# A change to a kernel

A Trainium2 kernel in Tile. Each change is traced through the code before it is run; then its result is given, and at the end why.

## The inputs

From the reference program:

~~~python
D_MODEL = 2048
BATCH = 1
SEQ = 512
DEPTH = 1
N_META = 16
SB_HEADS = 8
SB_HEAD_DIM = D_MODEL // 16
SB_WIDTH = SB_HEADS * SB_HEAD_DIM
POOL_WINDOWS = (2, 4, 8, 16)
POOL_GROUPS = len(POOL_WINDOWS)
POOL_WIDTH = D_MODEL // 2
POOL_GROUP_DIM = POOL_WIDTH // POOL_GROUPS
Q_BLOCK = 128
RMS_EPS = 1e-6
IN_SIZES = (SB_WIDTH, SB_WIDTH, SB_WIDTH, SB_WIDTH, POOL_WIDTH, POOL_WIDTH, D_MODEL, D_MODEL)
IN_COLS = sum(IN_SIZES)
DEPTH_2 = 2
MIX_WIDTH = D_MODEL
EPS = 1e-6
BLOCK = 128
NEG = -1e30
SWA_WIDTH = MIX_WIDTH // 2
SWA_HEAD_DIM = 64
SWA_Q_HEADS = SWA_WIDTH // SWA_HEAD_DIM
SWA_KV_HEADS = 2
SWA_GROUP = SWA_Q_HEADS // SWA_KV_HEADS
WINDOW = 128
MLA_WIDTH = MIX_WIDTH - SWA_WIDTH
MLA_V_DIM = 128
MLA_HEADS = MLA_WIDTH // MLA_V_DIM
MLA_NOPE_DIM = 128
MLA_ROPE_DIM = 64
MLA_QK_DIM = MLA_NOPE_DIM + MLA_ROPE_DIM
Q_LORA_RANK = 384
KV_LORA_RANK = 256
ROPE_THETA = 10000.0
A_Q = SWA_Q_HEADS * SWA_HEAD_DIM
A_KV = SWA_KV_HEADS * SWA_HEAD_DIM
A_GATE = SWA_WIDTH
def setup_inputs(seed=0):
    out = dict(first_inputs(seed))
    for name, value in second_inputs(seed + 1).items():
        if name != "x":
            out[name + "_2"] = value
    return out
def setup_inputs(seed=0):
    import zlib
    import numpy as np
    out = dict(_drawn_inputs(seed))
    spreads = {}
    factors = {'meta_tokens': 2.995,
     'norm_gain': 5.166,
     'attn_norm_g_2': 7.321,
     'swa_sinks_2': 29.784,
     'q_a_norm_g_2': 8.0,
     'kv_a_norm_g_2': 8.0,
     'final_norm_g_2': 8.096}
    for name, (base, spread) in spreads.items():
        noise = np.random.default_rng([zlib.crc32(name.encode()), seed]).standard_normal(out[name].shape)
        drawn = base * np.exp(spread * noise) if base else spread * noise
        out[name] = __import__('jax').numpy.asarray(drawn.astype(out[name].dtype))
    for name, factor in factors.items():
        out[name] = (out[name] * factor).astype(out[name].dtype)
    return out
~~~

## The kernel

This version passes the check below. Parts that the changes do not touch are left out, as marked.

~~~python
import numpy as np
import concourse.bass as bass
import concourse.tile as tile
from concourse import mybir
F32 = mybir.dt.float32
F32R = mybir.dt.float32r
AF = mybir.ActivationFunctionType
ALU = mybir.AluOpType
AX = mybir.AxisListType
PSUM = bass.MemoryType.PSUM
DRAM = bass.MemoryType.DRAM
P = 128
D = 2048
KT = D // P
S = 512
# ... lines 16 to 33 stand in the diff
ZW = [512, 400, 272, 144, 16]
ZN = [128, 128, 128, 128, 16]
def mmcost(n):
    return max(108.0, 216.0 * n / 512)
class Unit:
    def __init__(self, chunks, body):
# ... lines 40 to 49 stand in the diff
class K:
    def __init__(self, nc, tc, ins, out):
        self.nc, self.tc, self.i, self.out = nc, tc, ins, out
        self.clock = 0.0
        self.gens = []
        self.side_live = 0
        self.hold = None
        self.held = []
    def U(self, name, dt=F32):
        return self.up.tile([P, UW], dt, tag="u", name=name)
    def UR(self, name):
        return self.U(name, F32R)
    def small(self, name):
        return self.smp.tile([P, 4], F32, tag="sm", name=name)
    def bank(self, name):
        return self.pp.tile([P, 512], F32, tag="b", name=name)
# ... lines 66 to 68 left out
    def done(self, n=1):
        self.side_live -= n
    def start(self, gen, ready=0.0):
        g = [gen, self.clock + ready, 0, False]
        self.gens.append(g)
        return g
    def advance(self, g):
        try:
            cost, delay, need = next(g[0])
# ... lines 78 to 89 left out
    def need(self, *gs):
        for g in gs:
            while not g[3]:
                if self.side_live + g[2] > SIDE_BANKS:
                    others = [x for x in self.gens if x is not g]
                    self.advance(others[0])
                else:
                    self.advance(g)
    def run(self, plan):
        plan = self.expand(plan)
        self.jobs = []
        for u in plan:
            if isinstance(u, Unit):
# ... lines 103 to 110 stand in the diff
                for cost in u.body():
                    self.clock += cost
                    self.poll()
            else:
                u()
        self.need(*list(self.gens))
    def fetch(self, n):
        while self.di < min(n, len(self.jobs)):
            j = self.jobs[self.di]
            if j.load is not None:
                if self.raw >= STAGE_BUFS:
                    break
                self.raw += 1
                t = j.tile = self.wp.tile([P, CH], F32, tag="ws", bufs=STAGE_BUFS, name="ws")
                cuts = [0, 256, j.w] if self.di == 0 else [0, j.w]
# ... lines 126 to 146 stand in the diff
                t3 = t[:, :w].rearrange("p (k c) -> p k c", c=64)
                self.nc.scalar.copy(h3[:, :, :64], t3)
                self.nc.vector.tensor_tensor(h3[:, :, 64:], t3, h3[:, :, :64].bitcast(F32), ALU.subtract)
                l = None
            else:
                l = self.wp.tile([P, CH], F32R, tag="wl", bufs=L_BUFS, name="wl")
                cuts = [0, 256, w] if self.si == 0 else [0, w]
                for a, b in zip(cuts, cuts[1:]):
                    self.nc.scalar.copy(h[:, a:b], t[:, a:b])
                    self.nc.vector.tensor_tensor(l[:, a:b], t[:, a:b], h[:, a:b].bitcast(F32), ALU.subtract)
# ... lines 157 to 166 stand in the diff
        w = self.split_w.pop(self.ci)
        self.ci += 1
        return w
    def expand(self, plan):
        out, left, mid = [], [], []
# ... lines 172 to 244 stand in the diff
        (ah, al), (bh, bl) = a, b
        mm = self.nc.tensor.matmul
        mm(out, ah, bh, start=start, stop=False, skip_group_check=skip)
        mm(out, ah, bl, start=False, stop=False, skip_group_check=skip)
        mm(out, al, bh, start=False, stop=stop, skip_group_check=skip)
    def low(self, l, src, h, eng=None):
        (eng or self.nc.vector).tensor_tensor(l, src, h.bitcast(F32), ALU.subtract)
    def split(self, h, l, src, eng=None):
        self.nc.scalar.copy(h, src)
        self.low(l, src, h, eng)
# ... lines 255 to 270 stand in the diff
            if sum(len(x) if isinstance(x, list) else 1 for _, x in self.held) >= 6:
                self.release()
        else:
            f(b)
    def release(self):
        self.need(self.hold)
# ... lines 277 to 280 left out
    def unit(self, src, rhs, evac, ntok=S, lo=0, kts=None, pre=None):
        nk = src.shape[-1] // P
        kts = kts or list(range(nk))
        chunks = [src[:, c:min(c + CH, nk * P)] for c in range(0, nk * P, CH)]
        def body():
            if pre:
                pre()
            if ntok <= 512:
                b = self.bank("pm")
                outs = [(b[:, :ntok], lo, lo + ntok)]
            else:
                h = ntok // 2
                b = [self.bank("pm"), self.bank("pm2")]
                outs = [(b[0][:, :h], lo, lo + h), (b[1][:, :h], lo + h, lo + ntok)]
# ... lines 295 to 299 left out
    def pair_unit(self, srcs, rhs, evacs, lo=0, kts=list(range(KT))):
# ... lines 301 to 320 left out
    def colsum(self, accs, n, name, ones=None):
# ... lines 322 to 324 left out
        for a, b in pcs:
            ps = self.side_bank(name)
# ... lines 327 to 330 left out
    def rms_gen(self, acc, n, nfeat, out, delay=8000, fast=False):
        ones = None
        if not fast:
            yield 0, delay, 0
            acc, ones = self.halves(acc, n), self.trir[:, P:]
# ... lines 336 to 338 left out
        for ps, a, b in self.colsum(acc, n, "pms", ones):
# ... lines 340 to 352 left out
    def sigmoid_of(self, p, n=S):
        nc = self.nc
        e = self.U("sg")
        nc.vector.tensor_scalar(e[:, :n], p, -80.0, None, ALU.max)
        nc.scalar.activation(e[:, :n], e[:, :n], AF.Exp, scale=-1.0)
        nc.scalar.activation(e[:, :n], e[:, :n], AF.Ln, bias=1.0)
        nc.scalar.activation(e[:, :n], e[:, :n], AF.Exp, scale=-1.0)
        return e
    def build(self):
        nc, tc, i = self.nc, self.tc, self.i
        with tc.tile_pool(name="cst", bufs=1) as cp, tc.tile_pool(name="wp", bufs=1, reuse_waits="tile") as self.wp, \
                tc.tile_pool(name="up", bufs=U_BUFS, reuse_waits="tile") as self.up, \
                tc.tile_pool(name="smp", bufs=16, reuse_waits="tile") as self.smp, \
                tc.tile_pool(name="pp", bufs=8, space=PSUM, reuse_waits="tile") as self.pp, \
# ... lines 367 to 384 stand in the diff
                self.layer(plan, l)
            self.run(plan)
    def vcol(self, base, n):
        return self.vec[:, base + n:base + n + 1]
    def block1(self, plan):
        nc, i = self.nc, self.i
        self.X = [None] * KT
        st = {}
        def load():
            acc = [self.U("acc0"), self.U("acc1")]
            xts = {}
            for n, kt in enumerate(EVEN_ODD):
                if n in (1, 8, 12):
                    self.fetch((1, 8, 12).index(n) + 1)
                xt = xts[kt] = self.U("xt")
                nc.sync.dma_start(xt[:, :NT], i["xT"][kt])
                if n == 0:
                    nc.sync.dma_start(self.vec, i["vec"])
            done = []
            def scale_x():
                kt = EVEN_ODD[len(done)]
                done.append(kt)
# ... lines 407 to 414 stand in the diff
                self.ahead(n + 1)
# ... lines 416 to 576 stand in the diff
            def f():
                for j in ([0, 1] if n == 0 else [n + 1] if n + 1 < KT else []):
                    sm[base + j] = self.U("sm")
                    nc.sync.dma_start(sm[base + j][:, :S], self.smd[base + j])
            return f
        def ev_ya(n):
            def f(b):
# ... lines 584 to 597 stand in the diff
                if n == 0:
                    self.oa.clear()
                t, mg = self.U("yp"), merged[n]
                nc.vector.tensor_tensor(t[:, :S], b, sm.pop(KT + n)[:, :S], ALU.mult)
                nc.vector.tensor_tensor(t[:, :S], t[:, :S], mg[:, :S], ALU.add)
                h, l = self.UR("mh"), self.UR("ml")
                self.split(h[:, :S], l[:, :S], t[:, :S])
                ms.append((h, l))
                merged[n] = None
# ... lines 607 to 609 left out
        acc = {}
        def ev_out(n):
            def f(b):
# ... lines 613 to 623 left out
                for a, t in ((0, hs), (1, fg)):
                    sq = self.U("sq")
# ... lines 626 to 631 left out
            def f():
                xres[n] = self.U("xr")
                nc.sync.dma_start(xres[n][:, :S], i["xT"][n][:, META:])
# ... lines 635 to 641 left out
    def rms_both(self, acc):
        nc = self.nc
        yield 0, 6000, 0
        hs = [self.halves(acc[n], S) for n in range(2)]
        yield 0, 3000, 2
        ms, m2, r2 = self.U("ms"), self.U("m2"), self.U("r2")
        for a, o, e in ((hs[0], ms, EPS), (hs[1], m2, None)):
            for ps, lo, hi in self.colsum(a, S, "pms", self.trir[:, P:]):
                if e:
                    nc.vector.tensor_scalar(o[:, :S], ps, -1.0 / D, e, ALU.mult, ALU.add)
# ... lines 652 to 657 stand in the diff
        nc.vector.tensor_scalar(m2[:, :S], m2[:, :S], EPS, None, ALU.add)
        yield from self.rsqrt(m2, r2, S)
        nc.vector.tensor_tensor(self.rsb[:, :S], r2[:, :S], self.rs1, ALU.mult)
        acc.clear()
    def stick(self, d):
        nc = self.nc
# ... lines 664 to 673 stand in the diff
        v4 = self.v4[d["n"] % 2]
        nc.scalar.copy(v4[:, 0], p4[:16, :P])
        self.low(v4[:, 1], p4[:16, :P], v4[:, 0])
        del v
        self.done(2)
        yield 5 * 109, 3000, 1
        z, sp, am, cum, spf, spa, af = {}, {}, {}, {}, {}, {}, {}
        rest = [self.UR("sph"), self.UR("spl")], [self.UR("ah"), self.UR("al")], [self.UR("ch"), self.UR("cl")]
        off = {2: 0, 3: 272, 4: 416}
# ... lines 683 to 690 left out
        def scores(b):
            nb, w, c0 = ZN[b], ZW[b], ZC0[b]
            z[b] = self.side_bank("z")
            o = z[b][:nb, :w]
            ks, qs = slice(b * P, b * P + nb), slice(c0, S)
# ... lines 696 to 717 left out
        def later(b):
# ... lines 719 to 745 left out
        for ops, need in (
            (((Z, 4), (Z, 3)), 1),
            (((soft, 4), (soft, 3), (Z, 2)), 1),
            (((halves, 4), (halves, 3), (soft, 2), (Z, 1)), 0),
            (((later, 3), (halves, 2), (soft, 1)), 0),
            (((later, 2), (halves, 1), (W, 4), (W, 3)), 1),
# ... lines 752 to 766 left out
        rest[2].clear()
        o = self.side_bank("o")
        c = 0
        for n, (x, y) in enumerate(((0, 0), (0, 1), (1, 0))):
            for b in range(5):
                vv = v4[:, x] if b == 4 else (vh, vl)[x][:, b * P:b * P + P]
                mm(o[:, ZC0[b]:S], vv, am[b][y], start=n == 0 and b == 0, stop=n == 2 and b == 4, skip_group_check=True)
                c += mmcost(ZW[b])
        t = self.U("of")
# ... lines 776 to 784 stand in the diff
        w2 = i["w_in_2"][l]
        st = {}
        def rs_ready():
# ... lines 788 to 798 stand in the diff
            st["K"] = []
            for kv in range(2):
                hh, ll = self.UR("khh"), self.UR("kll")
                src = t[64 * kv:64 * kv + 64, :S]
                own, oth = slice(64 * kv, 64 * kv + 64), slice(64 - 64 * kv, 128 - 64 * kv)
                nc.scalar.copy(hh[own, :S], src)
                nc.scalar.copy(hh[oth, :S], src)
                self.low(ll[own, :S], src, hh[own, :S])
                self.low(ll[oth, :S], src, hh[own, :S])
# ... lines 808 to 810 left out
        def va_gen(t):
            yield 0, 8000, 1
            ps = self.side_bank("pvt")
            for n in range(4):
                nc.tensor.transpose(ps[:, n * P:n * P + P], t[:, n * P:n * P + P], self.ident)
            p3 = ps.rearrange("p (a c) -> p a c", a=4)
            st["V"] = []
            for kv in range(2):
                h = self.UR("vh")
                h3 = h[:, :S].rearrange("p (a c) -> p a c", a=4)
                src = p3[:, :, 64 * kv:64 * kv + 64]
# ... lines 822 to 826 left out
        def stack(t):
            sa, sb = self.UR("sa"), self.UR("sb")
            nc.scalar.copy(sa[:64, :S], t[:64, :S])
            nc.scalar.copy(sb[64:, :S], t[64:, :S])
            self.low(sa[64:, :S], t[:64, :S], sa[:64, :S])
            self.low(sb[:64, :S], t[64:, :S], sb[64:, :S])
            return sa, sb
        qs = {}
# ... lines 835 to 841 stand in the diff
            e = self.sigmoid_of(p[:, :S])
            nc.gpsimd.tensor_tensor(gs[:, :S], p[:, :S], e[:, :S], ALU.mult)
            return gs
        def ev_ga(n):
            def f(b):
                self.need(st["gv"])
                self.swa_last = self.start(self.swa(l, n, qs.pop(n), gate(b), st["K"][n // 4], st["V"][n // 4], ya), 3000)
            return f
        def constants(**which):
            def f():
                for name, c in which.items():
                    t = self.U("lc")
                    nc.sync.dma_start(t[:, :S], i["lay"][:, c:c + S])
                    setattr(self, name, t)
            return f
        plan.append(self.pair_unit([w2[8], w2[9]], X, [ev_ka, ev_va]))
        plan.append(constants(dist=L_D))
# ... lines 859 to 864 left out
        def ev_c(key, n, last):
            def f(b):
                t = scaled(b, "cf")
                if n == 0:
                    accs[key] = self.U("cacc")
                sq = self.U("sq")
                nc.scalar.activation(sq[:, :S], t[:, :S], AF.Square)
                self.addto(accs[key], sq, S, n == 0)
                cf[key].append(t)
                if last:
                    st["g" + key] = self.start(norm_c(key))
# ... lines 876 to 902 left out
        def kr_unit():
            src = i["w_kr"][l]
            chunks = [(src[:, :512],), (src[:, 512:],)]
            def body():
                b = self.bank("pm")
                for c in range(2):
                    w = self.chunk()[0]
                    for n in range(8):
                        for p in range(2):
                            mm = nc.tensor.matmul
# ... lines 913 to 928 left out
        plan.append(constants(cos=L_COS, sin=L_SIN))
# ... lines 930 to 936 left out
            def f(b):
                gb[n] = gate(b)
# ... lines 939 to 945 left out
            def f(b):
                nc.scalar.copy(hh[:, :S], b)
                self.low(ll[:, :S], b, hh[:, :S])
# ... lines 949 to 1004 left out
        part = {}
        def ev_wa(n):
            def f(b):
                xr = xres.pop(n)
                part[n] = self.U("part")
                nc.vector.tensor_tensor(part[n][:, :S], b, xr[:, :S], ALU.add)
# ... lines 1011 to 1013 left out
            def f():
                for j in ([0, 1] if n == 0 else [n + 1] if n + 1 < KT else []):
                    xr = xres[j] = self.U("xr")
                    nc.sync.dma_start(xr[:, :S], self.xs[l][j])
                    if l == 0:
                        nc.gpsimd.tensor_tensor(xr[:, :S], xr[:, :S], self.rs1, ALU.mult)
# ... lines 1020 to 1039 left out
        acc = {}
# ... lines 1041 to 1064 left out
        H = S // 2
# ... lines 1066 to 1128 left out
        mm = nc.tensor.matmul
        ps, pr = {}, {}
# ... lines 1131 to 1164 left out
        S2 = None
# ... lines 1166 to 1188 left out
        y, h, lo = self.U("yf"), self.UR("yh"), self.UR("yl")
# ... lines 1190 to 1208 left out
        mm = nc.tensor.matmul
# ... lines 1210 to 1282 left out
        y, h, lo = self.U("yf"), self.UR("yh"), self.UR("yl")
# ... lines 1284 to 1300 left out
    a["w_in"] = even_odd(coltiles(v["w_in"][0], 80))
# ... lines 1302 to 1306 left out
    full = np.concatenate([w2[:, :, :2944], w2[:, :, 3008:]], axis=2)
# ... lines 1308 to 1346 left out
def kernel(**inputs):
# ... lines 1348 to 1351 left out
    ins = {n: nc.dram_tensor(n, t.shape, mybir.dt.from_np(t.dtype), kind="ExternalInput").ap() for n, t in arrays.items()}
# ... lines 1353 to 1358 left out
~~~

## The check

Each version is built for the chip and then run in the instruction-level simulator with its race detector on. The run must end, and the outputs must be finite and agree with the reference within bounds. A version can fail by a data race, a semaphore race, a deadlock, NaN or inf, wrong values, a read of memory that it has not written, or a refusal by the build. The simulator fills memory that was never written with NaN and refuses most reads of bytes that still belong to an earlier tile. Tile gives a tile its slot at its first write; tiles of one tag take their slots in the order in which the code first writes them, while other ready work may be reordered; a deadlock over slots is found when the kernel is built.

## Change 1, to the kernel above

~~~diff
--- before.py
+++ after.py
@@ -16,18 +16,18 @@
 META = 16
 NT = S + META
 EPS = 1e-6
-UW = NT
 CH = 1024
 STAGE_BUFS = 5
-H_BUFS = 4
-L_BUFS = 4
-AHEAD = 3
-U_BUFS = 75
+H_BUFS = 3
+L_BUFS = 3
+AHEAD = 2
+U_BUFS = 79
 HALF = META + S // 2
+UW = 2 * HALF
 EVEN_ODD = [*range(0, KT, 2), *range(1, KT, 2)]
-SIDE_BANKS = 5
+SIDE_BANKS = 4
 STEP = 2500
-C_ID, C_TRI, C_MASK, C_END = 0, 128, 256, 384
+C_ID, C_MASK, C_TRI, C_END = 0, 128, 256, 384
 L_COS, L_SIN, L_D, L_END = 0, 512, 1024, 1536
 V_NG, V_FG, V_G0, V_G1, V_FG2, V_PS, V_QA, V_KV, V_SK, V_END = 0, 16, 32, 48, 64, 80, 88, 94, 98, 130
 ZC0 = [0, 112, 240, 368, 496]
@@ -40,10 +40,14 @@
         self.chunks = chunks
         self.body = body
 class Job:
-    def __init__(self, load=None, src=None, acc=None, last=True, half=False):
-        self.load, self.src, self.acc, self.last, self.half = load, src, acc, last, half
+    def __init__(self, load=None, src=None, frees=(), half=False):
+        self.load, self.src, self.frees, self.half = load, src or self, frees, half
+        self.after = self.later = ()
         self.tile = None
-        self.w = (load if load is not None else acc).shape[-1]
+        self.w = load.shape[-1] if load is not None else src.w
+class Flush:
+    def __init__(self, unit):
+        self.unit = unit
 class Group:
     def __init__(self, blocks, X, evacs, cols, meta=0):
         self.b, self.X, self.evacs, self.cols, self.meta = blocks, X, evacs, cols, meta
@@ -103,8 +107,10 @@
                 for c in u.chunks:
                     if not isinstance(c, Job):
                         c = Job(load=c[0], half=True) if isinstance(c, tuple) else Job(load=c)
+                        c.frees = (c,)
                     self.jobs.append(c)
-        self.ci = self.si = self.di = self.ai = self.raw = 0
+        self.ci = self.si = self.di = self.raw = 0
+        self.late = ()
         self.split_w = {}
         for u in plan:
             if isinstance(u, Unit):
@@ -126,21 +132,14 @@
                 for a, b in zip(cuts, cuts[1:]):
                     self.nc.sync.dma_start(t[:, a:b], j.load[:, a:b])
             self.di += 1
-    def add(self, n):
-        while self.ai < min(n, self.di):
-            j = self.jobs[self.ai]
-            if j.acc is not None:
-                if j.src is not None:
-                    j.tile = j.src.tile
-                self.nc.gpsimd.dma_start(j.tile[:, :j.w], j.acc, accum_op=ALU.add)
-            self.ai += 1
     def ahead(self, n):
         n = min(n, len(self.jobs))
         while self.si < n:
-            self.fetch(self.si + 1)
-            self.add(self.si + 1)
             j = self.jobs[self.si]
-            t, w = j.tile, j.w
+            late = self.late
+            self.late = j.later
+            self.fetch(self.si + 1 + 2 * bool(j.after or late))
+            t, w = j.src.tile, j.w
             h = self.wp.tile([P, CH], F32R, tag="wh", bufs=H_BUFS, name="wh")
             if j.half:
                 h3 = h.rearrange("p (k c) -> p k c", c=P)
@@ -157,10 +156,12 @@
                     if self.si == 0 and a == 0:
                         self.first()
             self.split_w[self.si] = (h, l)
-            if j.last:
-                self.raw -= 1
+            self.raw -= len(j.frees)
+            for x, y in j.after:
+                self.nc.vector.tensor_tensor(x.tile[:, :w], x.tile[:, :w], y.tile[:, :w], ALU.add)
+            for x, y in late:
+                self.nc.gpsimd.dma_start(x.tile[:, :w], y, accum_op=ALU.add)
             self.si += 1
-            self.add(self.si + 2)
     def chunk(self):
         self.ahead(self.ci + 1 + AHEAD)
         self.fetch(self.si + STAGE_BUFS)
@@ -172,73 +173,85 @@
         for n, u in enumerate(plan):
             if isinstance(u, Group):
                 p1, p2, q5, p3, p6, p7, q4 = self.products(u)
-                l7, l4 = left or ([], [])
-                out += [p1, *l7, *mid, p2, q5, *l4, p3, p6]
-                left, mid = [[p7], [q4]], []
-            elif left and isinstance(u, Unit) and n + 1 < len(plan) and isinstance(plan[n + 1], Group):
+                x3, x7, x4 = [[x] for x in left] or ([], [], [])
+                out += [p1, *x3, *x7, *mid, p2, q5, *x4, p6]
+                left, mid = [p3, p7, q4], []
+            elif isinstance(u, Flush):
+                p3, p7, q4 = left
+                out += [p3, p7, u.unit, q4]
+                left = []
+            elif left and isinstance(u, Unit):
                 mid.append(u)
-            elif left:
-                out += left[0] + [u] + left[1] if isinstance(u, Unit) else left[0] + left[1] + [u]
-                left = []
             else:
                 out.append(u)
-        return out + [x for l in left for x in l]
+        return out
     def products(self, g):
         nc = self.nc
         b11, b21, b12, b22 = g.b
         st = {}
         lo, mid, hi = g.cols
         lom = lo - g.meta
-        job = {"p1": Job(load=b11, last=False), "p2": Job(load=b21), "p3": Job(load=b22), "p7": Job(load=b12, acc=b22)}
-        job["q5"] = Job(src=job["p1"], acc=b12, last=False)
-        job["p6"] = Job(src=job["p1"], acc=b22, last=False)
-        job["q4"] = Job(src=job["p1"], acc=b21)
+        p1, p2, p6, p3 = Job(load=b11), Job(load=b21), Job(load=b22), Job(load=b12)
+        q5, p7, q4 = Job(src=p1), Job(src=p3, frees=(p3,)), Job(src=p1, frees=(p1,))
+        p2.frees = (p2,)
+        p3.frees = (p6,)
+        p6.src, p3.src = p1, p6
+        p1.later = ((p1, b12),)
+        q5.after = ((p1, p6),)
+        p6.later = ((p3, b22), (p1, b21))
+        job = {"p1": p1, "p2": p2, "p3": p3, "q5": q5, "p6": p6, "p7": p7, "q4": q4}
         def product(key, op, region, first, after):
-            cols = slice(lom if key in ("p1", "p2", "p3", "p6") else lo, mid)
+            c0, c1 = (mid, hi) if op in ("A22", "S1", "S3") else (lom if key in ("p1", "p2", "p3", "p6") else lo, mid)
             def body():
-                w = self.chunk()
+                wh, wl = self.chunk()
                 if first:
-                    st[region] = self.bank("pm")
-                o = st[region][:, cols.start - lom:mid - lom]
+                    st[region] = self.bank("g" + region)
+                o = st[region][:, c0 - lom:c1 - lom] if c0 < mid else st[region][:, lo - lom:mid - lom]
                 mm = nc.tensor.matmul
-                wh, wl = w
                 nj = len(g.X)
-                for n in range(nj):
-                    xh, xl = g.X[n][op]
-                    src = slice(mid, hi) if op in ("A22", "S1", "S3") else cols
-                    xh, xl = xh[:, src], xl[:, src]
-                    sl = slice(n * P, n * P + P)
-                    mm(o, wh[:, sl], xh, start=first and n == 0, stop=False, skip_group_check=True)
-                    mm(o, wh[:, sl], xl, start=False, stop=False, skip_group_check=True)
-                    mm(o, wl[:, sl], xh, start=False, stop=n == nj - 1, skip_group_check=True)
-                    if n % 2:
-                        yield 6 * 118
+                for part in range(2):
+                    for n in range(nj):
+                        xh, xl, oh, ol = g.X[n][op]
+                        xh, xl = xh[:, oh + c0:oh + c1], xl[:, ol + c0:ol + c1]
+                        sl = slice(n * P, n * P + P)
+                        if part == 0:
+                            mm(o, wh[:, sl], xh, start=first and n == 0, stop=False, skip_group_check=True)
+                            mm(o, wh[:, sl], xl, start=False, stop=False, skip_group_check=True)
+                        else:
+                            mm(o, wl[:, sl], xh, start=False, stop=n == nj - 1, skip_group_check=True)
+                        if n % 4 == 3 or part == 0 and n % 2:
+                            yield 4 * 118
                 after(st[region])
             return Unit([job[key]], body)
-        wide, half = slice(0, mid - lom), slice(lo - lom, mid - lom)
+        wide = slice(0, mid - lom)
         one, two = slice(lom, mid), slice(mid, hi)
-        first_half = slice(lo, mid)
+        main = slice(lo - lom, mid - lom)
         def after1(a):
-            st["s"], st["v"], st["y0"], st["y1"] = self.U("s15"), self.U("vw"), self.U("y0"), self.U("y1")
-            nc.scalar.copy(st["s"][:, one], a[:, wide])
+            st["y0"], st["y1"] = self.U("y0"), self.U("y1")
+            nc.scalar.copy(st["y0"][:, two], a[:, main])
+            if g.meta:
+                nc.scalar.copy(st["y0"][:, hi:hi + g.meta], a[:, :g.meta])
         def after2(a):
             nc.scalar.copy(st["y0"][:, one], a[:, wide])
         def after5(c):
-            nc.scalar.copy(st["s"][:, two], c[:, half])
+            nc.vector.tensor_tensor(st["y1"][:, two], c[:, main], st["y0"][:, two], ALU.subtract)
         def after6(b):
-            v = st["v"]
-            nc.vector.tensor_tensor(v[:, one], b[:, wide], st["s"][:, one], ALU.add)
-            nc.vector.tensor_tensor(st["y1"][:, one], st["c"][:, wide], v[:, one], ALU.subtract)
+            y = st["y1"]
+            nc.vector.tensor_tensor(y[:, lo:mid], b[:, main], st["y0"][:, two], ALU.add)
+            if g.meta:
+                nc.vector.tensor_tensor(y[:, lom:lo], b[:, :g.meta], st["y0"][:, hi:hi + g.meta], ALU.add)
+        def after3(c):
+            v = st["y1"][:, one]
+            nc.vector.tensor_tensor(v, c[:, wide], v, ALU.subtract)
         def after7(b):
-            v, s = st["v"], st["s"]
-            nc.vector.tensor_tensor(v[:, two], b[:, half], s[:, first_half], ALU.add)
-            nc.vector.tensor_tensor(st["y1"][:, two], s[:, two], v[:, two], ALU.subtract)
+            w = st["y1"][:, two]
+            nc.vector.tensor_tensor(w, w, b[:, main], ALU.subtract)
             g.evacs[1](st["y1"])
         def after4(b):
-            nc.vector.tensor_tensor(st["y0"][:, two], b[:, half], st["s"][:, first_half], ALU.add)
+            nc.vector.tensor_tensor(st["y0"][:, two], b[:, main], st["y0"][:, two], ALU.add)
             g.evacs[0](st["y0"])
         return (product("p1", "A11", "a", True, after1), product("p2", "A12", "a", False, after2),
-                product("q5", "S1", "c", True, after5), product("p3", "S4", "c", False, lambda c: None),
+                product("q5", "S1", "c", True, after5), product("p3", "S4", "c", False, after3),
                 product("p6", "S2", "b", True, after6), product("p7", "S3", "b", False, after7),
                 product("q4", "A22", "b", False, after4))
     def mm3(self, out, a, b, start, stop, skip=False):
@@ -255,16 +268,27 @@
     def gemm(self, chunk, kts, rhs, outs, first, last, off=0, m=P, stride=None):
         st = stride or m
         wh, wl = chunk
+        mixed = self.ci < 4
         for n, kt in enumerate(kts):
             sl = slice(off + n * st, off + n * st + m)
-            xh, xl = rhs[kt]
+            xh, xl = rhs[kt][:2]
             a, z = first and n == 0, last and n == len(kts) - 1
             mm = self.nc.tensor.matmul
             for w, x, s, e in ((wh, xh, a, False), (wh, xl, False, False), (wl, xh, False, z)):
+                if w is wl and not mixed:
+                    continue
                 for ps, lo, hi in outs:
                     mm(ps, w[:, sl], x[:, lo:hi], start=s, stop=e)
             if n % 2 == 1 or n == len(kts) - 1:
-                yield (2 if n % 2 else 1) * 3 * sum(mmcost(hi - lo) for _, lo, hi in outs)
+                yield (2 if n % 2 else 1) * (3 if mixed else 2) * sum(mmcost(hi - lo) for _, lo, hi in outs)
+        if mixed:
+            return
+        for n, kt in enumerate(kts):
+            sl = slice(off + n * st, off + n * st + m)
+            for ps, lo, hi in outs:
+                mm(ps, wl[:, sl], rhs[kt][0][:, lo:hi], start=False, stop=last and n == len(kts) - 1)
+            if n % 4 == 3 or n == len(kts) - 1:
+                yield (n % 4 + 1) * sum(mmcost(hi - lo) for _, lo, hi in outs)
     def evacuate(self, f, b):
         if self.hold is not None and not self.hold[3]:
             self.held.append((f, b))
@@ -367,18 +391,18 @@
                 tc.tile_pool(name="dp", bufs=1, space=DRAM) as self.dp, tc.manual_schedule():
             nc.scalar.preload_act_table_set("natural_log_exp_and_others")
             self.vec = cp.tile([P, V_END], F32, name="vec")
-            self.cst = cp.tile([P, C_END], F32, name="cst")
+            self.cst = cp.tile([P, C_TRI], F32, name="cst")
             self.ident = self.cst[:, C_ID:C_ID + P]
             self.maskneg = self.cst[:, C_MASK:C_MASK + P]
             self.ones = cp.tile([P, P], F32, name="ones")
             nc.vector.memset(self.ones, 1.0)
             self.trir = cp.tile([P, 2 * P], F32R, name="trir")
             self.rsb = cp.tile([P, NT], F32, name="rsb")
-            self.rsq = cp.tile([P, S], F32, name="rsq")
-            self.rs1 = cp.tile([P, S], F32, name="rs1")
             self.v4 = [cp.tile([16, 2, P], F32R, name=f"v4_{n}") for n in range(2)]
             self.xs = [self.dp.tile([KT, P, S], F32, name=f"xs{n}") for n in range(2)]
             self.smd = self.dp.tile([2 * KT, P, S], F32, name="smd")
+            self.oad = [self.dp.tile([8, P, S], F32, name=f"oad{n}") for n in range(2)]
+            self.opd = [self.dp.tile([8, P, S], F32, name=f"opd{n}") for n in range(2)]
             plan = []
             self.block1(plan)
             for l in range(2):
@@ -407,8 +431,8 @@
                 xt = xts[kt]
                 h, l = self.UR("xh"), self.UR("xl")
                 g = self.vcol(V_NG, kt)
-                nc.scalar.activation(h, xt, AF.Copy, scale=g)
-                nc.vector.scalar_tensor_tensor(l, xt, g, h.bitcast(F32), ALU.mult, ALU.subtract)
+                nc.scalar.activation(h[:, :NT], xt[:, :NT], AF.Copy, scale=g)
+                nc.vector.scalar_tensor_tensor(l[:, :NT], xt[:, :NT], g, h[:, :NT].bitcast(F32), ALU.mult, ALU.subtract)
                 self.X[kt] = (h, l)
             self.first = scale_x
             for n in range(3):
@@ -416,161 +440,219 @@
                 while len(done) < (8, 12, KT)[n]:
                     scale_x()
             def sums():
-                nc.sync.dma_start(self.cst, i["cst"])
+                tri = self.U("tri")
+                nc.sync.dma_start(self.cst, i["cst"][:, :C_TRI])
+                nc.sync.dma_start(tri[:, :P], i["cst"][:, C_TRI:])
                 for kt in range(KT):
                     sq = self.U("sq")
-                    nc.scalar.activation(sq, xts[kt], AF.Square)
+                    nc.scalar.activation(sq[:, :NT], xts[kt][:, :NT], AF.Square)
                     a, e = acc[kt % 2], (nc.gpsimd, nc.vector)[kt % 2]
                     if kt < 2:
-                        e.tensor_copy(a, sq)
+                        e.tensor_copy(a[:, :NT], sq[:, :NT])
                     else:
-                        e.tensor_tensor(a, a, sq, ALU.add)
+                        e.tensor_tensor(a[:, :NT], a[:, :NT], sq[:, :NT], ALU.add)
                     if kt % 2:
                         yield 0, 1000, 0
                 st["build"] = self.start(build(xts))
-                nc.scalar.copy(self.trir[:, :P], self.cst[:, C_TRI:C_TRI + P])
+                nc.scalar.copy(self.trir[:, :P], tri[:, :P])
                 nc.vector.tensor_scalar(self.trir[:, P:], self.ones, -1.0, None, ALU.mult)
                 yield from self.rms_gen(acc, NT, D, self.rsb, 5000, True)
-                nc.vector.tensor_scalar(self.rsq, self.rsb[:, META:], P ** -0.5, None, ALU.mult)
             self.hold = self.start(sums(), 15000)
         def build(xts):
             for j in range(KT // 2):
                 x0, x1 = xts[2 * j], xts[2 * j + 1]
                 for n, x in ((0, x0), (1, x1)):
                     nc.scalar.activation(x[:, :NT], x[:, :NT], AF.Copy, scale=self.vcol(V_NG, 2 * j + n))
-                yield 0, 900, 0
+                yield 0, 600, 0
                 a, b = self.U("sa"), self.U("sb")
                 nc.vector.tensor_tensor(a[:, HALF:NT], x0[:, HALF:NT], x1[:, HALF:NT], ALU.subtract)
                 nc.gpsimd.tensor_tensor(b[:, HALF:NT], x0[:, META:HALF], x0[:, HALF:NT], ALU.subtract)
                 nc.vector.tensor_scalar(a[:, :META], x0[:, :META], -1.0, None, ALU.mult)
                 nc.vector.tensor_tensor(a[:, META:HALF], a[:, HALF:NT], x0[:, META:HALF], ALU.subtract)
                 nc.vector.tensor_tensor(b[:, :HALF], x1[:, :HALF], a[:, :HALF], ALU.add)
-                yield 0, 1500, 0
-                r = []
-                for t in (a, b):
-                    h, l = self.UR("sh"), self.UR("sl")
-                    self.split(h, l, t)
-                    r.append((h, l))
+                yield 0, 900, 0
+                h, l = self.UR("sh"), self.UR("sl")
+                self.split(h[:, :NT], l[:, :NT], a[:, :NT])
+                s4 = self.UR("s4")
+                self.split(s4[:, :HALF], s4[:, HALF:], b[:, :HALF])
+                b3.append(b)
                 X0, X1 = self.X[2 * j], self.X[2 * j + 1]
-                self.XS.append({"A11": X0, "A12": X1, "A22": X1, "S1": r[0], "S2": r[0], "S3": r[1], "S4": r[1]})
-                yield 0, 2000, 0
+                own = lambda x: (*x, 0, 0)
+                self.XS.append({"A11": own(X0), "A12": own(X1), "A22": own(X1), "S1": (h, l, 0, 0), "S2": (h, l, 0, 0),
+                                "S3": own(X0), "S4": (s4, s4, 0, HALF)})
+                yield 0, 900, 0
+        def build3():
+            self.need(st["build"])
+            for j, b in enumerate(b3):
+                h, l = self.X[2 * j]
+                c = slice(HALF, NT)
+                self.split(h[:, c], l[:, c], b[:, c])
+            self.X.clear()
         X = self.X
         XS = self.XS = []
+        b3 = []
         hd = [dict() for _ in range(8)]
-        self.oa, self.op = [], []
+        self.oa, self.op = [None] * 8, [None] * 8
         def wt(n):
             return i["w_in"][n]
+        def rs_mult(y, c=1.0, lo=META):
+            nc.vector.scalar_tensor_tensor(y[:, lo:NT], y[:, lo:NT], c, self.rsb[:, lo:NT], ALU.mult, ALU.mult)
+        def gate_gen(y, done):
+            yield 0, 0, 0
+            e, p = self.U("sg"), y[:, META:NT]
+            nc.vector.tensor_scalar(e[:, :S], p, -80.0, None, ALU.max)
+            yield 0, 1500, 0
+            nc.scalar.activation(e[:, :S], e[:, :S], AF.Exp, scale=-1.0)
+            yield 0, 500, 0
+            nc.scalar.activation(e[:, :S], e[:, :S], AF.Ln, bias=1.0)
+            yield 0, 500, 0
+            nc.scalar.activation(e[:, :S], e[:, :S], AF.Exp, scale=-1.0)
+            yield 0, 1500, 0
+            nc.gpsimd.tensor_tensor(e[:, :S], p, e[:, :S], ALU.mult)
+            done(e)
         def ev_gate(d, key):
-            def f(b):
-                p, gs = self.U("p"), self.U("gs")
-                nc.vector.tensor_tensor(p[:, :S], b, self.rsb[:, META:], ALU.mult)
-                e = self.sigmoid_of(p[:, :S])
-                nc.gpsimd.tensor_tensor(gs[:, :S], p[:, :S], e[:, :S], ALU.mult)
-                d[key] = gs
-            return f
+            def f(y):
+                rs_mult(y)
+                d["g", key] = self.start(gate_gen(y, lambda e: d.__setitem__(key, e)), 1500)
+            return f
+        def split_gen(y, lo, done, eng=None):
+            yield 0, 0, 0
+            h, l = self.UR("eh"), self.UR("el")
+            nc.scalar.copy(h[:, :NT - lo], y[:, lo:NT])
+            yield 0, 1000, 0
+            self.low(l[:, :NT - lo], y[:, lo:NT], h[:, :NT - lo], eng)
+            done((h, l))
         def ev_q(d):
-            def f(b):
-                q, h, l = self.U("q"), self.UR("qh"), self.UR("ql")
-                nc.vector.tensor_tensor(q[:, :S], b, self.rsq, ALU.mult)
-                self.split(h[:, :S], l[:, :S], q[:, :S])
-                d["q"] = (h, l)
-            return f
-        def full(b, name):
-            t = self.U(name)
-            if not isinstance(b, list):
-                nc.vector.tensor_tensor(t[:, :NT], b[:, :NT], self.rsb[:, :NT], ALU.mult)
-                return t
-            h = NT // 2
-            for n in range(2):
-                nc.vector.tensor_tensor(t[:, n * h:n * h + h], b[n][:, :h], self.rsb[:, n * h:n * h + h], ALU.mult)
-            return t
+            def f(y):
+                rs_mult(y, P ** -0.5)
+                d["gq"] = self.start(split_gen(y, META, lambda r: d.__setitem__("q", r)), 1500)
+            return f
         def ev_k(d):
-            def f(b):
-                t, h, l = full(b, "k"), self.UR("kh"), self.UR("kl")
-                self.split(h, l, t, nc.gpsimd)
-                d["k"] = (h, l)
-                d["gen"] = self.start(self.stick(d))
+            def f(y):
+                rs_mult(y, 1.0, 0)
+                def done(r):
+                    d["k"] = r
+                    self.need(d["gq"])
+                    d["gen"] = self.start(self.stick(d))
+                self.start(split_gen(y, 0, done, nc.gpsimd), 1500)
             return f
         def ev_v(d):
-            def f(b):
-                d["v"] = full(b, "v")
-            return f
-        def group(n0, evacs, meta=0):
-            blocks = [i["w_in"][n][:, c:c + CH] for n in (n0, n0 + 1) for c in (0, CH)]
+            def f(y):
+                rs_mult(y, 1.0, 0)
+                d["v"] = y
+            return f
+        def group(n0, n1, evacs, meta=0):
+            blocks = [i["w_in"][n][:, c:c + CH] for n in (n0, n1) for c in (0, CH)]
             return Group(blocks, XS, evacs, (META, HALF, NT), meta)
         def sig(n, p):
-            e = self.sigmoid_of(p)
+            self.start(sig_gen(n, p), 1500)
+        def sig_gen(n, p):
+            yield 0, 0, 0
+            e = self.U("sg")
+            nc.vector.tensor_scalar(e[:, :S], p, -80.0, None, ALU.max)
+            yield 0, 1500, 0
+            nc.scalar.activation(e[:, :S], e[:, :S], AF.Exp, scale=-1.0)
+            yield 0, 500, 0
+            nc.scalar.activation(e[:, :S], e[:, :S], AF.Ln, bias=1.0)
+            yield 0, 500, 0
+            nc.scalar.activation(e[:, :S], e[:, :S], AF.Exp, scale=-1.0)
             nc.sync.dma_start(self.smd[n], e[:, :S])
         def ev_m(n):
             def f(b):
                 p = self.U("p")
-                nc.vector.tensor_tensor(p[:, :S], b, self.rsb[:, META:], ALU.mult)
+                nc.vector.tensor_tensor(p[:, :S], b, self.rsb[:, META:NT], ALU.mult)
                 sig(n, p[:, :S])
             return f
         def sv_m(n):
             def f(y):
-                nc.vector.tensor_tensor(y[:, META:], y[:, META:], self.rsb[:, META:], ALU.mult)
-                sig(n, y[:, META:])
+                rs_mult(y)
+                sig(n, y[:, META:NT])
             return f
         us, gps, ug = {}, {}, {}
         def ev_u(t):
-            def f(b):
-                u = full(b, "uf")
-                g = t // 2
-                w = 2 << g
-                cur, k = u, 1
-                while k < w:
-                    nx = self.U("win")
-                    lo = META - w + 2 * k
-                    nc.gpsimd.tensor_tensor(nx[:, lo:], cur[:, lo:], cur[:, lo - k:NT - k], ALU.add)
-                    cur, k = nx, 2 * k
-                def rest():
-                    yield 0, 1300 * (g + 1) + 500, 0
-                    pl = self.U("pl")
-                    nc.vector.scalar_tensor_tensor(pl[:, :S], cur[:, META:], 1.0 / w, u[:, META:], ALU.mult, ALU.subtract)
-                    h, l = self.UR("plh"), self.UR("pll")
-                    self.split(h[:, :S], l[:, :S], pl[:, :S])
-                    us[t] = (h, l)
-                ug[t] = self.start(rest())
-            return f
+            def f(u):
+                rs_mult(u, 1.0, 0)
+                ug[t] = self.start(pool_gen(t, u), 1500)
+            return f
+        def pool_gen(t, u):
+            yield 0, 0, 0
+            g = t // 2
+            w = 2 << g
+            cur, k = u, 1
+            while k < w:
+                nx = self.U("win")
+                lo = META - w + 2 * k
+                nc.gpsimd.tensor_tensor(nx[:, lo:NT], cur[:, lo:NT], cur[:, lo - k:NT - k], ALU.add)
+                cur, k = nx, 2 * k
+                yield 0, 1400, 0
+            pl = self.U("pl")
+            nc.vector.scalar_tensor_tensor(pl[:, :S], cur[:, META:NT], 1.0 / w, u[:, META:NT], ALU.mult, ALU.subtract)
+            yield 0, 1000, 0
+            h, l = self.UR("plh"), self.UR("pll")
+            nc.scalar.copy(h[:, :S], pl[:, :S])
+            yield 0, 1000, 0
+            self.low(l[:, :S], pl[:, :S], h[:, :S])
+            us[t] = (h, l)
+        def spill_gen(t, src, dst):
+            yield 0, 0, 0
+            h, l = self.UR("sph"), self.UR("spl")
+            nc.scalar.copy(h[:, :S], src[:, :S])
+            nc.sync.dma_start(dst[0][t], h[:, :S].bitcast(F32))
+            yield 0, 1000, 0
+            self.low(l[:, :S], src[:, :S], h[:, :S])
+            nc.sync.dma_start(dst[1][t], l[:, :S].bitcast(F32))
         def mix(g):
             chunks = [i["w_pl"][g]]
             def body():
                 w = self.chunk()
-                self.need(ug.pop(2 * g), ug.pop(2 * g + 1))
+                self.need(ug.pop(2 * g), ug.pop(2 * g + 1), gps["g", 2 * g], gps["g", 2 * g + 1])
                 rhs = [us.pop(2 * g), us.pop(2 * g + 1)]
                 for e in range(2):
                     b = self.bank("pm")
                     yield from self.gemm(w, [0, 1], rhs, [(b, 0, S)], True, True, off=e * P, stride=2 * P)
                     t = 2 * g + e
-                    o, h, l = self.U("opf"), self.UR("oph"), self.UR("opl")
+                    o = self.U("opf")
                     nc.vector.scalar_tensor_tensor(o[:, :S], b, self.vcol(V_PS, t), gps.pop(t)[:, :S], ALU.mult, ALU.mult)
-                    self.split(h[:, :S], l[:, :S], o[:, :S])
-                    self.op.append((h, l))
+                    self.start(spill_gen(t, o, self.opd), 1500)
             return Unit(chunks, body)
-        NP = 6
+        def reload(dst, src, ts):
+            def f():
+                for t in ts:
+                    h, l = dst[t] = self.UR("rh"), self.UR("rl")
+                    nc.sync.dma_start(h[:, :S].bitcast(F32), src[0][t])
+                    nc.sync.dma_start(l[:, :S].bitcast(F32), src[1][t])
+            return f
+        self.spill_gen = spill_gen
+        NP = 8
         plan.append(load)
         plan.append(self.pair_unit([wt(48), wt(49)], X, [ev_m(0), ev_m(1)], lo=META, kts=EVEN_ODD))
         for n in range(2, NP):
             plan.append(self.unit(wt(48 + n), X, ev_m(n), lo=META, kts=EVEN_ODD))
-        plan.append(lambda: self.need(st["build"]))
-        for n in range(NP, 2 * KT, 2):
-            plan.append(group(48 + n, (sv_m(n), sv_m(n + 1))))
-        plan.append(XS.clear)
+        plan.append(build3)
+        def gate_group(n):
+            return [group(48 + n, 49 + n, (sv_m(n), sv_m(n + 1)))]
+        ms_ = iter(range(NP, 2 * KT, 2))
+        rest = []
+        for g in range(4):
+            a, b = 2 * g, 2 * g + 1
+            rest.append([group(32 + a, 33 + a, (ev_u(a), ev_u(b)), META)])
+            rest.append(gate_group(next(ms_)))
+            rest.append([group(40 + a, 41 + a, (ev_gate(gps, a), ev_gate(gps, b)))])
+            rest.append(gate_group(next(ms_)))
+            rest.append(gate_group(next(ms_)) + ([mix(g)] if g < 3 else []))
         for h in range(8):
             d = hd[h]
             d["n"] = h
-            plan.append(self.unit(wt(24 + h), X, ev_gate(d, "gs"), lo=META, kts=EVEN_ODD))
-            plan.append(self.unit(wt(h), X, ev_q(d), lo=META, kts=EVEN_ODD))
-            plan.append(self.unit(wt(16 + h), X, ev_v(d), ntok=NT, kts=EVEN_ODD))
-            plan.append(self.unit(wt(8 + h), X, ev_k(d), ntok=NT, kts=EVEN_ODD))
-        for g in range(4):
-            for t in (2 * g, 2 * g + 1):
-                plan.append(self.unit(wt(32 + t), X, ev_u(t), ntok=NT, kts=EVEN_ODD))
-            if g:
-                plan.append(mix(g - 1))
-            for t in (2 * g, 2 * g + 1):
-                plan.append(self.unit(wt(40 + t), X, ev_gate(gps, t), lo=META, kts=EVEN_ODD))
+            plan.append(group(h, 24 + h, (ev_q(d), ev_gate(d, "gs"))))
+            plan.append(group(8 + h, 16 + h, (ev_k(d), ev_v(d)), META))
+            for x in rest[h * 5 // 2:(h + 1) * 5 // 2]:
+                plan += x
+        def attention_done():
+            self.need(*list(self.gens))
+            reload(self.oa, self.oad, range(8))()
+        plan.append(Flush(mix(3)))
+        plan.append(XS.clear)
+        plan.append(attention_done)
         merged = [None] * KT
         sm = {}
         def pre_s(base, n):
@@ -584,14 +666,10 @@
                 merged[n] = self.U("mg")
                 nc.vector.tensor_tensor(merged[n][:, :S], b, sm.pop(n)[:, :S], ALU.mult)
             return f
-        def attention_done():
-            self.need(*list(self.gens))
-        plan.append(attention_done)
         for n in range(KT):
             plan.append(self.unit(i["w_au"][n], self.oa, ev_ya(n), pre=pre_s(0, n)))
-            if n == 3:
-                plan.append(mix(3))
-        plan.append(X.clear)
+            if n in (3, 7):
+                plan.append(reload(self.op, self.opd, range(n - 3, n + 1)))
         ms = []
         def ev_yp(n):
             def f(b):
@@ -652,6 +730,7 @@
                 else:
                     nc.vector.tensor_scalar(o[:, :S], ps, -1.0 / D, None, ALU.mult)
                 self.done()
+        self.rs1 = self.U("rs1")[:, :S]
         yield from self.rsqrt(ms, self.rs1, S, 4 * mmcost(S))
         nc.vector.tensor_tensor(m2[:, :S], m2[:, :S], self.rs1, ALU.mult)
         nc.vector.tensor_tensor(m2[:, :S], m2[:, :S], self.rs1, ALU.mult)
@@ -664,10 +743,11 @@
         mm = nc.tensor.matmul
         q, k, v = d.pop("q"), d.pop("k"), d.pop("v")
         yield 0, 3000, 2
+        self.need(d["g", "gs"])
         ps, p4 = self.side_bank("pv"), self.side_bank("pv4")
         for b in range(4):
             nc.tensor.transpose(ps[:, b * P:b * P + P], v[:, b * P:b * P + P], self.ident)
-        nc.tensor.transpose(p4[:16, :P], v[:, 4 * P:], self.ident)
+        nc.tensor.transpose(p4[:16, :P], v[:, 4 * P:NT], self.ident)
         vh, vl = self.UR("vh"), self.UR("vl")
         nc.scalar.copy(vh[:, :S], ps)
         self.low(vl[:, :S], ps, vh[:, :S])
@@ -776,9 +856,7 @@
         nc.vector.tensor_tensor(t[:, :S], o, d.pop("gs")[:, :S], ALU.mult)
         self.done()
         yield c, 1500, 0
-        h, l = self.UR("oh"), self.UR("ol")
-        self.split(h[:, :S], l[:, :S], t[:, :S])
-        self.oa.append((h, l))
+        yield from self.spill_gen(d["n"], t, self.oad)
     def layer(self, plan, l):
         nc, i = self.nc, self.i
         X = self.X
@@ -788,11 +866,10 @@
             if self.norm is not None:
                 self.need(self.norm)
                 self.norm = None
-                nc.vector.tensor_scalar(self.rsq, self.rsb[:, :S], 64 ** -0.5, None, ALU.mult)
-        def scaled(b, name, rs=None):
+        def scaled(b, name, c=1.0):
             rs_ready()
             t = self.U(name)
-            nc.vector.tensor_tensor(t[:, :S], b, (self.rsb if rs is None else rs)[:, :S], ALU.mult)
+            nc.vector.scalar_tensor_tensor(t[:, :S], b, c, self.rsb[:, :S], ALU.mult, ALU.mult)
             return t
         def ev_ka(b):
             t = scaled(b, "kf")
@@ -835,7 +912,7 @@
         self.ya = ya = []
         def ev_qa(n):
             def f(b):
-                qs[n] = stack(scaled(b, "qf", self.rsq))
+                qs[n] = stack(scaled(b, "qf", 64 ** -0.5))
             return f
         def gate(b):
             p, gs = scaled(b, "p"), self.U("gs")
~~~

### Trace

**Step 1. The hunks, in order.**
- Constants: `UW` 528 to 544, `U_BUFS` 75 to 79, `H_BUFS`/`L_BUFS` 4 to 3, `AHEAD` 3 to 2, `SIDE_BANKS` 5 to 4; `C_TRI` and `C_MASK` swap.
- `Job`, `ahead`: staged `ws` tiles now change through `later` (gpsimd accumulate DMA) and `after` (vector add).
- `expand`, `products`: new order, PSUM regions a, c, b; `s15` and `vw` vanish, y0/y1 serve as scratch.
- `gemm`: the `wl` matmuls move to a second pass, except while `self.ci < 4`.
- `build`: `rsq`, `rs1` leave the constant pool; DRAM tiles `oad`, `opd` arrive.
- `block1`: slices to `NT`, S3 stored into X0, S4 packed into one tile; groups for every head; evacuations become generators.
- Spill and reload of `oa`/`op`; `rs1` as a U tile; `stick` and `scaled` adapted.

**Step 2. Space, in bytes per partition.** Before, with each slot padded to 32 bytes: 75·2112 = 158400; weights 20480 + 16384 + 16384 = 53248; constants 544 + 1536 + 512 + 1024 + 2112 + 2048 + 2048 + 2048 = 11872; small 512. Sum 224032. After: 79·2176 = 171904; 20480 + 12288 + 12288 = 45056; 544 + 1024 + 512 + 1024 + 2112 + 2048 = 7264; 512. Sum 224736, up 704. The Trainium skill's SBUF page gives 224 KiB active (229376) less a 16 KiB descriptor scratch. The passing sum already exceeds 212992, so that reserve is not taken in full here; 4640 bytes remain below the active size. The exact ceiling is not printed.

**Step 3. Can a split slot be retaken too early?** `chunk` at ci calls `ahead(ci + 3)`, so tiles ci, ci+1, ci+2 fill three slots. Tile ci+2 replaces ci-1, whose matmuls were issued already. The old pair, 3 ahead with 4 slots, stood in the same relation. `load` calls `ahead` up to 3, which also fits.

**Step 4. Staged tiles.** Steady order: p1', p3, p7, p2', q5', q4, p6'. T1 holds b11. p1's `later` runs one job after p1, after that job's split, giving b11+b12 for q5. `q5.after` then adds T6 = b22, giving the p6 operand. p6's `later` adds b22 into T3 = b12 (for p7) and b21 into T1 (for q4). All agree with the old sums. Does each target have a tile? At p1', `late` is true, so `fetch(si+3)` covers p1', p3, p7. At q5', q4 and p6' are covered. At the flush p3 is itself the next job. Loads are 4 and frees are 4 (p2; p6 by p3; p3 by p7; p1 by q4). At p1' the live set up to p7 is T1, T6, T1', T3: four of five, so the fetch does not break early.

**Step 5. Arithmetic.** With META, lom=0, lo=16, mid=272, hi=528. after1 puts P1 in y0[272:528] and its 16 meta columns in y0[528:544], inside 544. after5: y1[272:528] = q5-P1. after6: y1[16:272] = p6+P1, and y1[0:16] likewise. after3: c minus that, with c = q5+p3. after7: minus (p6+p7). after4: y0[272:528] += p6+p7+q4. These equal the old formulas, and p6 is read before p7 adds. In bank c, q5 starts columns 16:272 and p3 first touches 0:16. The PSUM page says `first_mm` clears bits over the whole bank, so p3 overwrites there.

**Step 6. Operands.** S4 uses `(s4, s4, 0, HALF)`: high 0:272, low 272:544, both written. S3 is X0's columns 272:528, overwritten by `build3` after the plain units; A11 needs only columns below 272. A22 is X1, untouched. `build3` first does `self.need(st["build"])`. Eight evacuations are held or passed before it, so the hold generator has been forced and the key exists. Pairs such as (h, 24+h) rely on no pairing in the host: the signs sit in X and in the final subtracts.

**Step 7. PSUM banks.** At p1' regions a', c, b are live; at a mid `mix`, a', b and one `pm`. With four side banks that is 7. Whether `stick` can ask for a fifth side bank lies in lines partly left out.

**Step 8. gemm.** `start` falls on the first `wh` matmul of the first chunk and `stop` on the last `wl` matmul of the last chunk; each group stays in its own bank, and the sum is only reordered.

**Step 9. Generators.** Does `stick` find q, v and gs? v arrives at p7, k at q4; k's `done` calls `self.need(d["gq"])`, and `stick` calls `self.need(d["g", "gs"])`. `attention_done` snapshots the generators. Could head 7's `stick` start after that snapshot? Its k arrives in the first of three following groups, tens of microseconds earlier, so it should be in the list, though `poll` is not printed. mix(3)'s spills and the last `sig_gen` start before the snapshot. `mix(g)` needs both `ug` and both gate generators before its pops.

**Step 10. Reload.** `h[:, :S].bitcast(F32)` is filled from `oad`/`opd` by a sync DMA, F32 to F32, so no cast; the DMA page ties casts to GpSimd, and none occurs. The bits were spilled already rounded. Whether a builder check wants an F32R producer for matmul operands is not something the Trainium skill says.

**Step 11. Engine rules.** `after3`, `after6`, `after7` and `scaled` each have one PSUM input. The gpsimd operands in `gate_gen`, `pool_gen` and `split_gen` are SBUF. `rs1` is written by `rsqrt` before its readers. `tri` is loaded before the copy into `trir`. The host layout of `cst` is left out.

**Step 12. U slots.** XS pins 32 + 16 + 8 = 56 of 79. Spilling frees the 32 that `oa` and `op` formerly held. The remaining 23 serve one `stick`, two groups' y tiles and pooling; the exact peak is in unseen lines.

**Step 13. Weighing.** No printed line yields a certain fault. The riskiest new access is the accumulate into T3 and T1, closed by `self.fetch(self.si + 1 + 2 * bool(j.after or late))`. Residual risks are slot exhaustion (deadlock) and a build refusal. The forecast is that the version passes.

Verdict before the run: it passes the check (chance of passing: 66 in 100).

### Result

The version passed the check. It also gave the right result on a Trainium2 chip.

## Why change 1 passed

A near version was refused by the build:

~~~text
AssertionError: matmul output partition dimension mismatch: expected 32 (lhsT free dimension), but got 16
  line 119, in run: self.poll()
  line 91, in poll: self.advance(g)
  line 81, in advance: cost, delay, need = next(g[0])
  line 748, in stick: nc.tensor.transpose(p4[:16, :P], v[:, 4 * P:], self.ident)
~~~

From that version to this one (the hunks that bear on the fault; 7 others are left out):

~~~diff
--- before.py
+++ after.py
@@ -559,11 +561,11 @@
             def f(b):
                 p = self.U("p")
-                nc.vector.tensor_tensor(p[:, :S], b, self.rsb[:, META:], ALU.mult)
+                nc.vector.tensor_tensor(p[:, :S], b, self.rsb[:, META:NT], ALU.mult)
                 sig(n, p[:, :S])
             return f
         def sv_m(n):
             def f(y):
-                nc.vector.tensor_tensor(y[:, META:], y[:, META:], self.rsb[:, META:], ALU.mult)
-                sig(n, y[:, META:])
+                rs_mult(y)
+                sig(n, y[:, META:NT])
             return f
         us, gps, ug = {}, {}, {}
@@ -746,5 +748,5 @@
         for b in range(4):
             nc.tensor.transpose(ps[:, b * P:b * P + P], v[:, b * P:b * P + P], self.ident)
-        nc.tensor.transpose(p4[:16, :P], v[:, 4 * P:], self.ident)
+        nc.tensor.transpose(p4[:16, :P], v[:, 4 * P:NT], self.ident)
         vh, vl = self.UR("vh"), self.UR("vl")
         nc.scalar.copy(vh[:, :S], ps)
~~~

The widened slot is where this could most easily break: `UW = 2 * HALF` is 544, while the data still ends at `NT` = 528. Any slice of a `U` tile left open at the end then grows by 16 columns. In `stick`, `v` is now a group's y1 tile, and `v[:, 4 * P:]` would be 544 - 512 = 32 wide, against the 16 partitions of `p4[:16, :P]`.

The near version kept that slice and was refused: "expected 32 (lhsT free dimension), but got 16", raised in that very call. This version writes `v[:, 4 * P:NT]`, which is 16 wide. The rule comes from the message: the output's partition count must equal the free size of the transposed operand. In the kernel before the change `UW` was `NT`, so 528 - 512 = 16 and the open slice was legal.

`sv_m` has the same trap. The near version's `y[:, META:]` would be 528 wide beside the 512 of `self.rsb[:, META:]`, and `rs_mult(y)` cuts both at `NT`. The near build stopped in `stick`, and its message does not tell whether that mismatch would be refused. Of a group's two y tiles, columns 528:544 are written only in y0, by `after1` when `g.meta` is set; no printed line writes them in y1, so bounding the read also avoids unwritten bytes.

The trace in hindsight. The forecast rested on Steps 4, 5 and 9, whose sums and orders recount correctly. The real risk was missed: Step 1 notes "slices to `NT`", yet the only open slice computed against 544 is `s4[:, HALF:]` in Step 6, and the `stick` transpose is not tested at all. The passing version has no fault there. Steps 2, 7, 9, 10 and 12 left doubts on unprinted lines or builder rules: the space ceiling, the side banks, `poll`, the F32R producer and the slot peak. The pass settles these for this build; the right result on the chip is a separate run.

To carry over. When a shared tile is made wider than its data, recompute every slice left open at the end against the new width, first where the width becomes a partition count, as in a transpose, or must match another operand.
